# Decoder layer with block attention, memory attention, spatial gating and layer norm

A Trainium2 kernel in Tile, and a series of changes to it. Each change is traced through the code, then its result is given.

The kernel splits activations and weights into `F32R` high and low parts with `split` and multiplies the parts on TensorE, accumulating in the PSUM tags `acc` and `sps` (3 + 3 banks); `aux` (2 banks) takes the attention products, the mixing of the spatial gate and the transposes. Memory values and keys come first. Then the generator `classic` (gates, attention heads, branch projections) is interleaved with `s_stream`, which forms eight 256 × 2048 × 1024 products by seven block products each. Intermediate results are spilled to DRAM tiles and loaded again on the `nc.sync` queue. `step` takes the callbacks waiting in `late`, advances one generator and then runs them, so an `acc` or `sps` result of `classic` or `s_stream` is evacuated one step after its last matmul, and `tick` advances the stages in `pending`. The end of the kernel projects with `w_o`, adds the scaled residual and normalises each token block; semaphores and slot waits follow from the recorded accesses to each tile.

## The inputs

The reference program's inputs, by name, type and shape:

~~~text
x: float32 [1, 256, 2048]
mem: float32 [1, 256, 2048]
w_in: float32 [2048, 15360]
w_mem_k: float32 [2048, 1024]
w_mem_v: float32 [2048, 1024]
w_s: float32 [8, 128, 128]
b_s: float32 [8, 128]
ln_v_g: float32 [1024]
ln_v_b: float32 [1024]
w_branch_attn: float32 [1024, 2048]
w_branch_sgu: float32 [1024, 2048]
w_branch_mem: float32 [1024, 2048]
w_out: float32 [2048, 2048]
ln_g: float32 [2048]
ln_b: float32 [2048]
~~~

## The kernel

This version passes the check below.

~~~python
from contextlib import ExitStack
import concourse.bass as bass
import concourse.tile as tile
from concourse import mybir
from concourse.masks import make_identity
from concourse._compat import with_exitstack
F32 = mybir.dt.float32
F32R = mybir.dt.float32r
AF = mybir.ActivationFunctionType
ALU = mybir.AluOpType
AX = mybir.AxisListType
P = 128
D = 2048
S = 256
W = 1024
KT = D // P
NH = 8
MH = 4
ALPHA = 2.0 ** 0.25
EPS = 1e-5
MASKED = -3.0e38
@with_exitstack
def decoder_layer(ctx, tc, xT, memT, x_tok, w_st, w_mv, w_mk, w_zc, w_qc, w_za, w_qk, w_ug, w_zg,
                  w_br, w_o, w_sT, sgu_bc, ln_g, ln_b, out):
    nc = tc.nc
    const = ctx.enter_context(tc.tile_pool(name="const", bufs=1))
    big = ctx.enter_context(tc.tile_pool(name="big", bufs=1))
    wts = ctx.enter_context(tc.tile_pool(name="wts", bufs=1))
    work = ctx.enter_context(tc.tile_pool(name="work", bufs=2))
    dram = ctx.enter_context(tc.tile_pool(name="dram", bufs=1, space=bass.MemoryType.DRAM))
    psum = ctx.enter_context(tc.tile_pool(name="psum", bufs=1, space=bass.MemoryType.PSUM))
    def w1(name, shape=(P, S)):
        return work.tile(list(shape), F32, tag="w1", name=name, bufs=8)
    def w2(name, shape=(P, 512)):
        return work.tile(list(shape), F32, tag="w2", name=name, bufs=6)
    def spill(name, shape, dt=F32):
        return dram.tile(list(shape), dt, tag=name, name=name)
    def new_acc(name):
        return psum.tile([P, 512], F32, tag="acc", name=name, bufs=3)
    def new_sps(name):
        return psum.tile([P, 512], F32, tag="sps", name=name, bufs=3)
    def new_aux(name, shape):
        return psum.tile(list(shape), F32, tag="aux", name=name, bufs=2)
    def split(hi, lo, v):
        nc.scalar.activation(hi, v, AF.Copy)
        nc.vector.tensor_tensor(lo, v, hi.bitcast(F32), op=ALU.subtract)
    late, pending = [], []
    def step(run):
        old = late[:]
        del late[:]
        run()
        for fn in old:
            fn()
    def tick():
        for item in list(pending):
            item.pop(0)()
            if not item:
                pending.remove(item)
    def flush():
        while late:
            step(lambda: None)
        while pending:
            tick()
    chunks, held_at = [], {}
    raw, ready, act_raw = {}, [], {}
    ptr = {"load": 0, "half": 0}
    hold = {}
    def load_chunk(i):
        t = wts.tile([P, 2, 1024], F32, tag="raw", name=f"raw{i}", bufs=2)
        raw[i] = t
        if i < 8:
            a = w2(f"mraw{i}", (P, 2, S))
            act_raw[i] = a
            if i == 0:
                for kk in range(2):
                    nc.sync.dma_start(a[:, kk], memT[:, kk])
                    for c in (slice(0, 512), slice(512, 1024)):
                        nc.sync.dma_start(t[:, kk, c], chunks[i][:, kk, c])
                return
            nc.sync.dma_start(a, memT[:, 2 * i:2 * i + 2, :])
        for h in range(2) if i < 4 else (slice(0, 2),):
            nc.sync.dma_start(t[:, h], chunks[i][:, h])
    def prep_half():
        i, h = divmod(ptr["half"], 2)
        while ptr["load"] <= min(i + 1, len(chunks) - 1):
            load_chunk(ptr["load"])
            ptr["load"] += 1
        ptr["half"] += 1
        if i in held_at:
            hi, lo = held_at[i](h)
            split(hi, lo, raw[i][:, h].rearrange("p (k c) -> p k c", c=S))
        else:
            hi = wts.tile([P, 1024], F32R, tag="hi", name=f"hi{i}_{h}", bufs=3)
            lo = wts.tile([P, 1024], F32R, tag="lo", name=f"lo{i}_{h}", bufs=3)
            n = 512 if i == 0 else 1024
            for c in range(0, 1024, n):
                split(hi[:, c:c + n], lo[:, c:c + n], raw[i][:, h, c:c + n])
            ready.append((hi, lo))
        if h == 1:
            del raw[i]
            if ptr["load"] < len(chunks) and ptr["load"] <= i + 2:
                load_chunk(ptr["load"])
                ptr["load"] += 1
    def c_half(ahead=2):
        while len(ready) < ahead + 1 and ptr["half"] < 2 * len(chunks):
            prep_half()
        return ready.pop(0)
    for w in (w_mv, w_mk, w_zc, w_qc):
        chunks += [w[j] for j in range(8)]
    chunks += [w_br[2 * 8 + j] for j in range(8)]
    chunks += [w_za[j] for j in range(8)]
    chunks += [w_qk[j] for j in range(16)]
    chunks += [w_br[j] for j in range(8)]
    chunks += [w_ug[j] for j in range(8)]
    chunks += [w_zg[j] for j in range(8)]
    chunks += [w_br[8 + j] for j in range(8)]
    def held(i, kh):
        def dst(h):
            k0 = 8 * kh + 4 * h
            if not hold:
                hold[0] = big.tile([P, KT, 2 * S], F32R, tag="hl", name="hold")
                hold[1] = [wts.tile([P, 4, 2 * S], F32R, tag=("rA", "rB")[q % 2], name=f"hold{q}",
                                    bufs=(2, 4)[q % 2]) for q in range(4)]
            t = hold[0][:, k0:k0 + 4] if i == 0 else hold[1][k0 // 4]
            return t[:, :, 0:S], t[:, :, S:2 * S]
        return dst
    for j in range(16):
        if j >= 12:
            pass
        chunks.append(w_o[j])
        if j in (4, 7, 10, 13):
            held_at[len(chunks) - 1] = held(*divmod((4, 7, 10, 13).index(j), 2))
    chunks = [c.rearrange("p (h f) -> p h f", h=2) for c in chunks]
    def channels_mm(ps, x, hi, lo, first, last):
        nc.tensor.matmul(ps, hi, x, start=first, stop=False)
        nc.tensor.matmul(ps[:, S:2 * S], lo, x[:, 0:S], start=False, stop=last)
    def channel_tile(xs, name, fin):
        ps = new_acc(name)
        for h in range(2):
            hi, lo = c_half()
            for k in range(8):
                c = slice(k * P, (k + 1) * P)
                channels_mm(ps, xs(8 * h + k), hi[:, c], lo[:, c], h == 0 and k == 0, h == 1 and k == 7)
            if h == 1:
                def done():
                    fin(ps)
                    tick()
                late.append(done)
            yield
    def joined(out_ap, ps, name):
        lo = w1(f"{name}l")
        nc.scalar.activation(lo, ps[:, S:2 * S], AF.Copy)
        nc.vector.tensor_tensor(out_ap, ps[:, 0:S], lo, op=ALU.add)
    def rstd_of(mv, n, name):
        v = work.tile([P, n], F32, tag="rs_v", name=f"{name}v")
        r = work.tile([P, n], F32, tag="rs_r", name=f"{name}r")
        t = work.tile([P, n], F32, tag="rs_t", name=f"{name}t")
        nc.vector.tensor_scalar(v, mv[:, :, 1], EPS, None, op0=ALU.add)
        nc.scalar.activation(r, v, AF.Sqrt)
        nc.vector.reciprocal(r, r)
        nc.vector.tensor_tensor(t, r, r, op=ALU.mult)
        nc.vector.tensor_tensor(t, t, v, op=ALU.mult)
        nc.vector.tensor_scalar(t, t, -0.5, 1.5, op0=ALU.mult, op1=ALU.add)
        nc.vector.tensor_tensor(r, r, t, op=ALU.mult)
        return r
    zero = const.tile([P, P], F32, name="zero")
    nc.vector.memset(zero, 0.0)
    warm = new_aux("warm", (P, P))
    for i in range(8):
        nc.tensor.matmul(warm, zero, zero, start=True, stop=True)
    ident = const.tile([P, P], F32, name="ident")
    make_identity(nc, ident)
    mask = const.tile([P, 384], F32, name="mask")
    nc.gpsimd.memset(mask, 0.0)
    for c0 in (0, 256):
        nc.gpsimd.affine_select(out=mask[:, c0:c0 + P], in_=mask[:, c0:c0 + P], compare_op=ALU.is_ge,
                                fill=MASKED, base=0, pattern=[[-1, P]], channel_multiplier=1)
    xhl = big.tile([P, KT, 2 * S], F32R, tag="hl", name="xhl")
    xT_v = xT.rearrange("p (f g k) s -> g p f k s", f=2, g=2)
    xhl_v = xhl.rearrange("p (f g k) s -> g p f k s", f=2, g=2)
    xf_d = {(f, g): spill(f"xf{f}_{g}", (P, 4, 2 * P)) for f in (1, 2, 3, 4) for g in range(2)}
    def x_stages():
        X, F = {}, {}
        def load(g):
            def go():
                X[g] = wts.tile([P, 2, 4, S], F32, tag="rB", name=f"X{g}", bufs=4)
                nc.sync.dma_start(X[g], xT_v[g])
            return go
        def parts(g, f):
            return lambda: split(xhl_v[g][:, f, :, 0:S], xhl_v[g][:, f, :, S:2 * S], X[g][:, f])
        def sums(g):
            def go():
                F[g] = wts.tile([P, 4, 4, P], F32, tag="rA", name=f"F{g}", bufs=2)
                a11, a12 = (X[g][:, f, :, 0:P] for f in range(2))
                a21, a22 = (X[g][:, f, :, P:S] for f in range(2))
                s1, s2, s3, s4 = (F[g][:, i] for i in range(4))
                nc.vector.tensor_tensor(s1, a21, a22, op=ALU.add)
                nc.vector.tensor_tensor(s2, s1, a11, op=ALU.subtract)
                nc.vector.tensor_tensor(s3, a11, a21, op=ALU.subtract)
                nc.vector.tensor_tensor(s4, a12, s2, op=ALU.subtract)
            return go
        def sum_parts(g, i):
            def go():
                t = wts.tile([P, 4, 2 * P], F32R, tag="xsf", name=f"xw{g}{i}", bufs=3)
                split(t[:, :, 0:P], t[:, :, P:2 * P], F[g][:, i])
                late.append(lambda: nc.sync.dma_start(xf_d[i + 1, g], t.bitcast(F32)))
            return go
        return ([load(0), load(1)], [fn for g in range(2) for fn in
                                     [parts(g, 0), parts(g, 1), sums(g)] + [sum_parts(g, i) for i in range(4)]])
    x_loads, x_work = x_stages()
    UNITS = 8
    PRODUCTS = ("M1", "M5", "M6", "M3", "M7", "M4", "M2")
    FORM = {"M5": 1, "M6": 2, "M3": 4, "M7": 3}
    rt, shl, xsf, sp = {}, {}, {}, {}
    def s_load(u, blk, h):
        if u >= UNITS:
            return
        tag, bufs = ("rA", 2) if blk == 0 else ("rB", 4)
        t = wts.tile([P, 2048], F32, tag=tag, name=f"b{blk}_{u}_{h}", bufs=bufs)
        nc.sync.dma_start(t, w_st[u, blk, h])
        rt[u, blk, h] = t
    B11, B12, B22, B21 = range(4)
    def s_prep(s):
        u, r = divmod(s, 14)
        if u >= UNITS:
            return
        p, h = divmod(r, 2)
        p = PRODUCTS[p]
        if p in FORM:
            t = wts.tile([P, 4, 2 * P], F32R, tag="xsf", name=f"xf{s}", bufs=3)
            nc.sync.dma_start(t.bitcast(F32), xf_d[FORM[p], h])
            xsf[s] = t
        b = lambda blk: rt[u, blk, h]
        sub = lambda o, x, y: nc.vector.tensor_tensor(o, x, y, op=ALU.subtract)
        src = {"M1": B11, "M5": B11, "M6": B11, "M4": B11, "M3": B22, "M7": B12, "M2": B21}[p]
        if p == "M5":
            sub(b(B11), b(B12), b(B11))
        elif p == "M6":
            sub(b(B11), b(B22), b(B11))
        elif p == "M4":
            sub(b(B11), b(B21), b(B11))
        hi = wts.tile([P, 2048], F32R, tag="shl", name=f"sh{s}", bufs=4)
        lo = wts.tile([P, 2048], F32R, tag="shl", name=f"sl{s}", bufs=4)
        split(hi, lo, b(src))
        shl[s] = (hi, lo)
        if p == "M3":
            sub(b(B12), b(B22), b(B12))
            s_load(u, B21, h)
        elif p == "M7":
            s_load(u + 1, B12, h)
        elif p == "M4":
            s_load(u + 1, B11, h)
        elif p == "M2":
            s_load(u + 1, B22, h)
    def snap(name):
        return work.tile([P, 512], F32, tag="snap", name=name, bufs=5)
    def s_stream(finish):
        bank, kept = {}, {}
        def keep(name, ps):
            kept[name] = snap(name)
            nc.scalar.activation(kept[name], ps, AF.Copy)
        def result(u, t, n, ps, name):
            r = kept[name]
            nc.vector.tensor_tensor(r, ps, r, op=ALU.add)
            finish(u, t, n, r)
        def evacuate(u, p):
            if p == "M1":
                keep(f"k1_{u}", bank["b"])
            elif p == "M5":
                keep(f"k5_{u}", bank["d"])
            elif p == "M6":
                keep(f"k6_{u}", bank["b"])
            elif p == "M3":
                result(u, 0, 1, bank["d"], f"k6_{u}")
            elif p == "M7":
                keep(f"k7_{u}", bank["b"])
                result(u, 1, 1, bank["b"], f"k5_{u}")
            elif p == "M4":
                result(u, 1, 0, bank["c"], f"k7_{u}")
            else:
                result(u, 0, 0, bank["a"], f"k1_{u}")
        BANK = {"M1": "b", "M6": "b", "M7": "b", "M5": "d", "M3": "d", "M4": "c", "M2": "a"}
        for s in range(14 * UNITS):
            u, r = divmod(s, 14)
            p, h = divmod(r, 2)
            p = PRODUCTS[p]
            if h == 0 and p in ("M1", "M5", "M4", "M2"):
                bank[BANK[p]] = new_sps(f"s{p}_{u}")
            ps = bank[BANK[p]]
            hi, lo = shl.pop(s)
            for kk in range(4):
                k = 4 * h + kk
                if p in FORM:
                    ah, al = xsf[s][:, kk, 0:P], xsf[s][:, kk, P:2 * P]
                else:
                    k += 0 if p == "M1" else 8
                    t = P if p == "M4" else 0
                    ah, al = xhl[:, k, t:t + P], xhl[:, k, S + t:S + t + P]
                c = slice(kk * 512, (kk + 1) * 512)
                first = h == 0 and kk == 0 and p in ("M1", "M5", "M4", "M2")
                last = h == 1 and kk == 3
                nc.tensor.matmul(ps, ah, hi[:, c], start=first, stop=False, skip_group_check=True)
                nc.tensor.matmul(ps, ah, lo[:, c], start=False, stop=False, skip_group_check=True)
                nc.tensor.matmul(ps, al, hi[:, c], start=False, stop=last, skip_group_check=True)
            xsf.pop(s, None)
            s_prep(s + 2)
            if h == 1:
                late.append(lambda u=u, p=p: evacuate(u, p))
            yield
    memhl = [wts.tile([P, 4, 2 * S], F32R, tag="shl", name=f"memhl{q}", bufs=4) for q in range(4)]
    mem_k = lambda k: memhl[k // 4][:, k % 4, :]
    x_k = lambda k: xhl[:, k, :]
    mv_d = {(t, n): spill(f"mv{t}{n}", (P, 512)) for t in range(2) for n in range(2)}
    mk_d = [spill(f"mk{j}", (P, S)) for j in range(8)]
    def store(dst, src):
        late.append(lambda: nc.sync.dma_start(dst, src))
    def mem_values():
        ps = [[new_acc(f"mv{t}{n}") if t + n < 2 else new_sps(f"mv{t}{n}") for n in range(2)] for t in range(2)]
        for kp in range(8):
            if kp == 0:
                load_chunk(0)
                ptr["load"] = 1
            a = act_raw.pop(kp)
            n = 1 if kp == 0 else 2
            for c in range(0, 2, n):
                k = 2 * kp + c
                d = memhl[k // 4][:, k % 4:k % 4 + n]
                split(d[:, :, 0:S], d[:, :, S:2 * S], a[:, c:c + n])
            for kk in range(2):
                k = 2 * kp + kk
                hi, lo = c_half(1 if k == 0 else 2)
                xh, xl = ([mem_k(k)[:, o + t * P:o + (t + 1) * P] for t in range(2)] for o in (0, S))
                for t in range(2):
                    for lhs, rhs in ((xh[t], hi), (xh[t], lo), (xl[t], hi)):
                        for n in range(2):
                            nc.tensor.matmul(ps[t][n], lhs, rhs[:, n * 512:(n + 1) * 512],
                                             start=(k == 0 and rhs is hi and lhs is xh[t]),
                                             stop=(k == KT - 1 and lhs is xl[t]))
                if kp in (5, 6) and kk == 0:
                    x_loads[kp - 5]()
                yield
        def evacuate():
            for t in range(2):
                for n in range(2):
                    v = w2(f"mvs{t}{n}")
                    if n:
                        nc.scalar.activation(v, ps[t][n], AF.Copy)
                    else:
                        nc.vector.tensor_copy(v, ps[t][n])
                    store(mv_d[t, n], v)
        late.append(evacuate)
    def mem_keys():
        for j in range(8):
            def fin(ps, j=j):
                v = w1(f"mk{j}")
                joined(v, ps, f"mk{j}")
                store(mk_d[j], v)
            yield from channel_tile(mem_k, f"mk{j}", fin)
    def run(gen):
        left = [True]
        def go():
            left[0] = next(gen, "end") != "end"
        while left[0]:
            step(go)
            yield
    for _ in run(mem_values()):
        pass
    for i, _ in enumerate(run(mem_keys())):
        if i >= 1 and x_work:
            x_work.pop(0)()
    while x_work:
        x_work.pop(0)()
        step(lambda: None)
    for blk in (B11, B12, B22):
        for h in range(2):
            s_load(0, blk, h)
    s_prep(0)
    s_prep(1)
    yhl = {}
    def new_y(b):
        yhl[b] = big.tile([P, NH, 2 * S], F32R, tag="y", name=f"yhl{b}")
    def put_y(b, j, y):
        split(yhl[b][:, j, 0:S], yhl[b][:, j, S:2 * S], y)
    def gate_tiles(w, func, d):
        for j in range(8):
            def fin(ps, j=j):
                v = w1(f"{w}{j}")
                joined(v, ps, f"{w}{j}")
                nc.scalar.activation(v, v, func)
                store(d[j], v)
            yield from channel_tile(x_k, f"{w}{j}", fin)
    szc_d, sza_d, gu_d = ([spill(f"{n}{j}", (P, S)) for j in range(8)] for n in ("szc", "sza", "gu"))
    MSC = float(2 * P) ** -0.5
    def mem_head(h, q):
        st = {}
        def fetch():
            st["k"] = w2(f"mkh{h}", (P, 2, S))
            st["v"] = w2(f"mvh{h}", (P, 2, S))
            for kk in range(2):
                nc.sync.dma_start(st["k"][:, kk], mk_d[2 * h + kk])
            for t in range(2):
                nc.sync.dma_start(st["v"][:, t], mv_d[t, h // 2][:, (h % 2) * S:(h % 2 + 1) * S])
        def scores():
            ps = new_aux(f"ms{h}", (P, 2, S))
            for t in range(2):
                for kk in range(2):
                    nc.tensor.matmul(ps[:, t], q[kk][:, t * P:(t + 1) * P], st["k"][:, kk],
                                     start=(t == 0 and kk == 0), stop=(t == 1 and kk == 1), skip_group_check=True)
            mx = work.tile([P, 2], F32, tag="mx", name=f"mmx{h}")
            sm = work.tile([P, 2], F32, tag="sm", name=f"msm{h}")
            nc.vector.tensor_reduce(mx, ps, axis=AX.X, op=ALU.max)
            nc.vector.tensor_scalar(mx, mx, -MSC, None, op0=ALU.mult)
            p = w2(f"mp{h}", (P, 2, S))
            for t in range(2):
                nc.scalar.activation(p[:, t], ps[:, t], AF.Exp, bias=mx[:, t:t + 1], scale=MSC,
                                     accum_out=sm[:, t:t + 1])
            nc.vector.reciprocal(sm, sm)
            for t in range(2):
                nc.vector.tensor_scalar(p[:, t], p[:, t], sm[:, t:t + 1], None, op0=ALU.mult)
            st["p"] = p
        def transposes():
            ps = new_aux(f"mpt{h}", (P, 2, S))
            for mi in range(2):
                for t in range(2):
                    nc.tensor.transpose(ps[:, mi, t * P:(t + 1) * P], st["p"][:, t, mi * P:(mi + 1) * P], ident)
            st["pt"] = w2(f"mptT{h}", (P, 2, S))
            nc.scalar.activation(st["pt"], ps, AF.Copy)
            st["z"] = [w1(f"szc{h}{dt}") for dt in range(2)]
            for dt in range(2):
                nc.sync.dma_start(st["z"][dt], szc_d[2 * h + dt])
        def values():
            ps = new_aux(f"mo{h}", (P, 2, S))
            for dt in range(2):
                for mi in range(2):
                    nc.tensor.matmul(ps[:, dt], st["v"][:, mi, dt * P:(dt + 1) * P], st["pt"][:, mi],
                                     start=(dt == 0 and mi == 0), stop=(dt == 1 and mi == 1), skip_group_check=True)
            for dt in range(2):
                y = st["z"][dt]
                nc.vector.tensor_tensor(y, ps[:, dt], y, op=ALU.mult)
                put_y(2, 2 * h + dt, y)
        return fetch, [scores, transposes, values]
    def mem_attention():
        for h in range(MH):
            q = [w1(f"qc{h}{kk}") for kk in range(2)]
            fetch, stages = mem_head(h, q)
            fetch()
            for kk in range(2):
                def fin(ps, kk=kk, q=q):
                    joined(q[kk], ps, f"qc{h}{kk}")
                yield from channel_tile(x_k, f"qc{h}_{kk}", fin)
            late.append(lambda stages=stages: pending.append(stages))
    SC = float(P) ** -0.5
    va_d = {(t, n): spill(f"va{t}{n}", (P, 512)) for t in range(2) for n in range(2)}
    def moba_head(h, q, k):
        st = {}
        def scores():
            ps = new_aux(f"s{h}", (P, 384))
            nc.tensor.matmul(ps[:, 0:P], q[:, 0:P], k[:, 0:P], start=True, stop=False, skip_group_check=True)
            nc.tensor.matmul(ps[:, P:384], q[:, P:S], k, start=False, stop=True, skip_group_check=True)
            p = w2(f"p{h}", (P, 384))
            nc.vector.scalar_tensor_tensor(p, ps, SC, mask, op0=ALU.mult, op1=ALU.add)
            mx = work.tile([P, 2], F32, tag="mx", name=f"mx{h}")
            sm = work.tile([P, 2], F32, tag="sm", name=f"sm{h}")
            for i, sl in enumerate((slice(0, P), slice(P, 384))):
                nc.vector.tensor_reduce(mx[:, i:i + 1], p[:, sl], axis=AX.X, op=ALU.max, negate=True)
            for i, sl in enumerate((slice(0, P), slice(P, 384))):
                nc.scalar.activation(p[:, sl], p[:, sl], AF.Exp, bias=mx[:, i:i + 1], scale=1.0,
                                     accum_out=sm[:, i:i + 1])
            nc.vector.reciprocal(sm, sm)
            for i, sl in enumerate((slice(0, P), slice(P, 384))):
                nc.vector.tensor_scalar(p[:, sl], p[:, sl], sm[:, i:i + 1], None, op0=ALU.mult)
            st["p"] = p
            st["v"], st["z"] = w1(f"vah{h}", (P, 2, P)), w1(f"sza{h}")
            for t in range(2):
                nc.sync.dma_start(st["v"][:, t], va_d[t, h // 4][:, (h % 4) * P:(h % 4 + 1) * P])
            nc.sync.dma_start(st["z"], sza_d[h])
        def transposes():
            ps = new_aux(f"pt{h}", (P, 384))
            for i in range(3):
                nc.tensor.transpose(ps[:, i * P:(i + 1) * P], st["p"][:, i * P:(i + 1) * P], ident)
            st["pt"] = w2(f"ptT{h}", (P, 384))
            nc.scalar.activation(st["pt"], ps, AF.Copy)
        def values():
            ps = new_aux(f"o{h}", (P, S))
            nc.tensor.matmul(ps, st["v"][:, 0], st["pt"][:, 0:S], start=True, stop=False, skip_group_check=True)
            nc.tensor.matmul(ps[:, P:S], st["v"][:, 1], st["pt"][:, S:384], start=False, stop=True,
                             skip_group_check=True)
            y = st["z"]
            nc.vector.tensor_tensor(y, ps, y, op=ALU.mult)
            put_y(0, h, y)
        return [scores, transposes, values]
    def block_attention():
        for h in range(NH):
            q, k = w1(f"qT{h}"), w1(f"kT{h}")
            for t, n in ((q, "q"), (k, "k")):
                def fin(ps, t=t, n=n):
                    joined(t, ps, f"{n}{h}")
                yield from channel_tile(x_k, f"{n}{h}", fin)
            late.append(lambda h=h, q=q, k=k: pending.append(moba_head(h, q, k)))
    vg = [None]
    vstat = {}
    def sgu_norm():
        v = vg[0]
        vst = work.tile([P, 2, 2, 6], F32, tag="vst", name="vst")
        vmv = work.tile([P, 2, 2], F32, tag="vmv", name="vmv")
        def first():
            for t in range(2):
                for n in range(2):
                    c = slice(n * 512, (n + 1) * 512)
                    nc.scalar.activation(v[:, t, c], v[:, t, c], AF.Gelu_apprx_tanh)
                    nc.vector.bn_stats(vst[:, t, n], v[:, t, c])
        def second():
            for t in range(2):
                nc.vector.bn_aggr(vmv[:, t], vst[:, t].rearrange("p a b -> p (a b)"))
            vr = rstd_of(vmv, 2, "vg")
            for t in range(2):
                nc.vector.tensor_scalar(v[:, t], v[:, t], vmv[:, t, 0:1], vr[:, t:t + 1], op0=ALU.subtract,
                                        op1=ALU.mult)
        return [first, second]
    def sgu_gate(j):
        st = {}
        def fetch():
            st["c"] = w2(f"sc{j}", (P, 3, P))
            st["w"] = w1(f"ws{j}", (P, P))
            st["u"] = w1(f"gu{j}")
            nc.sync.dma_start(st["c"], sgu_bc[j].partition_broadcast(P))
            nc.sync.dma_start(st["w"], w_sT[:, j * P:(j + 1) * P])
            nc.sync.dma_start(st["u"], gu_d[j])
            nc.gpsimd.affine_select(out=st["w"], in_=st["w"], compare_op=ALU.is_ge,
                                    fill=0.0, base=0, pattern=[[1, P]], channel_multiplier=-1)
        def scale():
            v = vg[0][:, :, j * P:(j + 1) * P]
            for i, op in ((0, ALU.mult), (1, ALU.add)):
                nc.vector.tensor_tensor(v, v, st["c"][:, i][:, None, :].to_broadcast([P, 2, P]), op=op)
        def mix(z):
            ps = new_aux(f"mix{j}", (P, 2, P))
            for c in range(2):
                nc.tensor.matmul(ps[:, c], vg[0][:, c, j * P:(j + 1) * P], st["w"], start=(c == 0), stop=(c == 1),
                                 skip_group_check=True)
            m = w1(f"m{j}", (P, 2, P))
            nc.vector.tensor_tensor(m, ps, st["c"][:, 2][:, None, :].to_broadcast([P, 2, P]), op=ALU.add)
            m2 = m.rearrange("p c t -> p (c t)")
            nc.vector.tensor_tensor(m2, m2, st["u"], op=ALU.mult)
            nc.vector.tensor_tensor(m2, m2, z, op=ALU.mult)
            put_y(1, j, m2)
        return fetch, scale, mix
    def gating():
        for j in range(8):
            fetch, scale, mix = sgu_gate(j)
            fetch()
            def fin(ps, j=j, scale=scale, mix=mix):
                scale()
                z = w1(f"zg{j}")
                joined(z, ps, f"zg{j}")
                nc.scalar.activation(z, z, AF.Silu)
                pending.append([lambda: None, lambda: mix(z)])
            yield from channel_tile(x_k, f"zg{j}", fin)
    gl_d = {(b, t, n): spill(f"gl{b}{t}{n}", (P, 512)) for b in range(3) for t in range(2) for n in range(4)}
    mc_d = {(i, t, n): spill(f"mc{i}{t}{n}", (P, 512)) for i in range(2) for t in range(2) for n in range(4)}
    mhl = []
    def gated_branch(b, order):
        for n in range(4):
            ps = [new_acc(f"b{b}_{n}{t}") for t in range(2)]
            g, prev = {}, {}
            for t in range(2):
                g[t] = w2(f"sg{b}{t}{n}")
                nc.sync.dma_start(g[t], gl_d[b, t, n])
                nc.scalar.activation(g[t], g[t], AF.Sigmoid)
            for half in range(4):
                hi, lo = c_half()
                for kk in range(2):
                    k = 2 * half + kk
                    c = slice(kk * 512, (kk + 1) * 512)
                    for t in range(2):
                        yh, yl = (yhl[b][:, k, o + t * P:o + (t + 1) * P] for o in (0, S))
                        nc.tensor.matmul(ps[t], yh, hi[:, c], start=(k == 0), stop=False)
                        nc.tensor.matmul(ps[t], yh, lo[:, c], start=False, stop=False)
                        nc.tensor.matmul(ps[t], yl, hi[:, c], start=False, stop=(k == 7))
                if half == 3:
                    late.append(lambda n=n, ps=ps, g=g: gated(b, order, n, ps, g))
                yield
    def gated(b, order, n, ps, g):
        for t in range(2):
            if order:
                prev = w2(f"mp{b}{t}{n}")
                nc.sync.dma_start(prev, mc_d[order - 1, t, n])
            nc.vector.tensor_tensor(g[t], ps[t], g[t], op=ALU.mult)
            if order:
                nc.vector.tensor_tensor(g[t], g[t], prev, op=ALU.add)
            if order < 2:
                store(mc_d[order, t, n], g[t])
            else:
                pending.append([lambda t=t: merged(n, t, g[t])])
        tick()
    def merged(n, t, m):
        if t == 0:
            mhl.append(wts.tile([P, 4, 2 * S], F32R, tag="shl", name=f"mhl{n}", bufs=4))
        ps = new_aux(f"mT{n}{t}", (P, 4, P))
        for i in range(4):
            nc.tensor.transpose(ps[:, i], m[:, i * P:(i + 1) * P], ident)
        split(mhl[n][:, :, t * P:(t + 1) * P], mhl[n][:, :, S + t * P:S + (t + 1) * P], ps)
    def s_finish(u, t, n, r):
        if u in GATES:
            b, half = GATES[u]
            store(gl_d[b, t, 2 * half + n], r)
        elif u == 2:
            store(va_d[t, n], r)
        else:
            if vg[0] is None:
                vg[0] = big.tile([P, 2, W], F32, tag="vg", name="vg")
            nc.scalar.activation(vg[0][:, t, n * 512:(n + 1) * 512], r, AF.Copy)
            if (t, n) == (0, 0):
                pending.append(sgu_norm())
    GATES = {0: (2, 0), 1: (2, 1), 3: (0, 0), 4: (0, 1), 6: (1, 0), 7: (1, 1)}
    def classic():
        yield from gate_tiles("zc", AF.Silu, szc_d)
        new_y(2)
        yield from mem_attention()
        yield from drain()
        yield from gated_branch(2, 0)
        yield from gate_tiles("za", AF.Silu, sza_d)
        new_y(0)
        yield from block_attention()
        yield from drain()
        yield from gated_branch(0, 1)
        yield from gate_tiles("ug", AF.Gelu_apprx_tanh, gu_d)
        new_y(1)
        yield from gating()
        yield from drain()
        yield from gated_branch(1, 2)
    def drain():
        yield None
        while pending:
            tick()
            yield None
    C_STEPS, S_STEPS = 160, 14 * UNITS
    LEAD, TAIL = 2, 14
    cs, ss = classic(), s_stream(s_finish)
    done_c = done_s = 0
    for _ in run(cs):
        done_c += 1
        while done_s < S_STEPS and done_s * (C_STEPS - LEAD - TAIL) < (done_c - LEAD) * S_STEPS:
            step(lambda: next(ss))
            done_s += 1
    flush()
    xres = big.tile([P, 2, D], F32, tag="y", name="xres")
    nc.sync.dma_start(xres, x_tok.rearrange("t p d -> p t d"))
    g_bc = wts.tile([P, D], F32, tag="rB", name="g_bc", bufs=4)
    nc.sync.dma_start(g_bc, ln_g.partition_broadcast(P))
    b_bc = wts.tile([P, D], F32, tag="rB", name="b_bc", bufs=4)
    nc.sync.dma_start(b_bc, ln_b.partition_broadcast(P))
    fst = work.tile([P, 2, 8, 6], F32, tag="fst", name="fst", bufs=1)
    def out_mm(ps, t, k, hi, lo, n, first, last):
        m = mhl[k // 4][:, k % 4]
        mh, ml = m[:, t * P:(t + 1) * P], m[:, S + t * P:S + (t + 1) * P]
        nc.tensor.matmul(ps[:, 0:n], mh, hi, start=first, stop=False)
        nc.tensor.matmul(ps[:, 0:n], mh, lo, start=False, stop=False)
        nc.tensor.matmul(ps[:, 0:n], ml, hi, start=False, stop=last)
    def residual(ps, t, c0, n):
        r = xres[:, t, c0:c0 + n]
        nc.vector.scalar_tensor_tensor(r, r, ALPHA, ps[:, 0:n], op0=ALU.mult, op1=ALU.add)
        for c in range(c0, c0 + n, 256):
            nc.vector.bn_stats(fst[:, t, c // 256], xres[:, t, c:c + 256])
    def normalise(t):
        mv2 = work.tile([P, 1, 2], F32, tag="fmv", name=f"fmv{t}")
        nc.vector.bn_aggr(mv2[:, 0], fst[:, t].rearrange("p a b -> p (a b)"))
        rs = rstd_of(mv2, 1, f"f{t}")
        for c0, n in ((0, 512), (512, 512), (1024, 512), (1536, 256), (1792, 256)):
            c = slice(c0, c0 + n)
            r = xres[:, t, c]
            nc.vector.scalar_tensor_tensor(r, r, mv2[:, 0, 0:1], g_bc[:, c], op0=ALU.subtract, op1=ALU.mult)
            nc.vector.scalar_tensor_tensor(r, r, rs[:, 0:1], b_bc[:, c], op0=ALU.mult, op1=ALU.add)
            nc.sync.dma_start(out[t, :, c], r)
    for n in range(3):
        ps = [new_acc(f"o{n}_{t}") for t in range(2)]
        for kq in range(8):
            hi, lo = c_half()
            for kk in range(2):
                k = 2 * kq + kk
                c = slice(kk * 512, (kk + 1) * 512)
                for t in range(2):
                    out_mm(ps[t], t, k, hi[:, c], lo[:, c], 512, k == 0, k == KT - 1)
        for t in range(2):
            residual(ps[t], t, n * 512, 512)
    for t in range(2):
        for i, c0 in enumerate((1536, 1792)):
            ps = new_sps(f"o{3 + i}_{t}")
            for k in range(KT):
                v = hold[0][:, k] if i == 0 else hold[1][k // 4][:, k % 4]
                out_mm(ps, t, k, v[:, 0:S], v[:, S:2 * S], S, k == 0, k == KT - 1)
            residual(ps, t, c0, S)
        normalise(t)
_ARGS = ['xT', 'memT', 'x_tok', 'w_st', 'w_mv', 'w_mk', 'w_zc', 'w_qc', 'w_za', 'w_qk', 'w_ug', 'w_zg',
         'w_br', 'w_o', 'w_sT', 'sgu_bc', 'ln_g', 'ln_b']
def _layout(inputs):
    import numpy as np
    a = {n: np.asarray(v) for n, v in inputs.items()}
    def act_t(v):
        return v[0].T.reshape(KT, P, S).transpose(1, 0, 2)
    def stat(w):
        k, n = w.shape
        return w.reshape(k // P, P, n // P, P).transpose(2, 1, 0, 3).reshape(n // P, P, k)
    def mov(w):
        return w.reshape(8, 2, P, W).transpose(0, 2, 1, 3).reshape(8, P, 2 * W)
    def blocks(w):
        b = w.reshape(2, 2, 4, P, 2, 512).transpose(0, 4, 1, 3, 2, 5).reshape(2, 2, 2, P, D)
        return np.stack([b[0, 0], b[0, 1], b[1, 1], b[1, 0]])
    w_in = a["w_in"]
    col = lambda i, n=W: w_in[:, i * W:i * W + n]
    q, k = stat(col(0)), stat(col(1))
    br = [a[n].reshape(2, 4, P, 4, 512).transpose(3, 0, 2, 1, 4).reshape(8, P, D)
          for n in ("w_branch_attn", "w_branch_sgu", "w_branch_mem")]
    wide = a["w_out"][:, :1536].reshape(4, 4, P, 3, 512).transpose(3, 0, 2, 1, 4).reshape(12, P, D)
    narrow = a["w_out"][:, 1536:].reshape(2, 8, P, 2, S).transpose(3, 0, 2, 1, 4).reshape(4, P, D)
    w_o = [wide[:4], narrow[:1], wide[4:6], narrow[1:2], wide[6:8], narrow[2:3], wide[8:10], narrow[3:], wide[10:]]
    gate = lambda b, half: col(9 + 2 * b + half)
    return {
        "xT": act_t(a["x"]),
        "memT": act_t(a["mem"]),
        "x_tok": a["x"].reshape(2, P, D),
        "w_st": np.stack([blocks(w) for w in (gate(2, 0), gate(2, 1), col(2), gate(0, 0), gate(0, 1), col(5),
                                              gate(1, 0), gate(1, 1))]),
        "w_mv": mov(a["w_mem_v"]),
        "w_mk": stat(a["w_mem_k"]),
        "w_zc": stat(col(8)),
        "w_qc": stat(col(7)),
        "w_za": stat(col(3)),
        "w_qk": np.stack([q, k], 1).reshape(16, P, D),
        "w_ug": stat(col(4)),
        "w_zg": stat(col(6)),
        "w_br": np.concatenate(br, 0),
        "w_o": np.concatenate(w_o, 0),
        "w_sT": a["w_s"].transpose(2, 0, 1).reshape(P, W),
        "sgu_bc": np.stack([v.reshape(8, P) for v in (a["ln_v_g"], a["ln_v_b"], a["b_s"])], 1),
        "ln_g": a["ln_g"],
        "ln_b": a["ln_b"],
    }
def kernel(**inputs):
    import numpy as _np
    import concourse.bacc as _bacc
    import concourse.tile as _tile
    from concourse import mybir as _mybir
    from concourse.bass_utils import run_bass_kernel_spmd as _run
    nc = _bacc.Bacc("TRN2", target_bir_lowering=False, num_devices=1, dynamic_dma_scratch_size=1024)
    laid = _layout(inputs)
    arrays, args = {}, []
    for name in _ARGS:
        v = _np.ascontiguousarray(laid[name])
        arrays[f"in_{name}_dram"] = v
        args.append(nc.dram_tensor(f"in_{name}_dram", v.shape, _mybir.dt.from_np(v.dtype), kind="ExternalInput").ap())
    args.append(nc.dram_tensor("out_0_dram", (2, P, D), F32, kind="ExternalOutput").ap())
    with _tile.TileContext(nc, schedule_with_timeline_sim=True) as tc:
        decoder_layer(tc, *args)
    r = _run(nc, [arrays], core_ids=[0])
    return _np.asarray(r.results[0]["out_0_dram"]).reshape(1, S, D)
~~~

## The check

Each version is built for the chip and then run in the instruction-level simulator with its race detector on. The run must end, and the outputs must be finite and agree with the reference within bounds. A version can fail by a data race (a PSUM bank conflict among them), a semaphore race, a deadlock, NaN or inf, wrong values, a read of memory that it has not written, or a refusal by the build. The simulator fills memory that was never written with NaN and refuses most reads of bytes that still belong to an earlier tile. Tile gives a tile its slot at its first write; tiles of one tag take their slots in the order in which the code first writes them, while other ready work may be reordered; a deadlock over slots is found when the kernel is built.

## Change 1, to the kernel above

~~~diff
--- before.py
+++ after.py
@@ -228,7 +228,7 @@
         p = PRODUCTS[p]
         if p in FORM:
             t = wts.tile([P, 4, 2 * P], F32R, tag="xsf", name=f"xf{s}", bufs=3)
-            nc.sync.dma_start(t.bitcast(F32), xf_d[FORM[p], h])
+            nc.sync.dma_start(t, xf_d[FORM[p], h])
             xsf[s] = t
         b = lambda blk: rt[u, blk, h]
         sub = lambda o, x, y: nc.vector.tensor_tensor(o, x, y, op=ALU.subtract)
~~~

The load of the stored activation sums in `s_prep` passes the `F32R` tile `t` straight to `nc.sync.dma_start`, without its `F32` bitcast. Two things are to be checked: whether a copy from the `F32` buffer `xf_d` into an `F32R` destination is one that the `nc.sync` queue can carry, and whether `xsf[s]` receives the exact bits that `sum_parts` stored.

`t` is made with dtype `F32R`, and `xf_d[FORM[p], h]` comes from `spill`, whose default is `dt=F32`. The edited line is issued on `nc.sync`, a hardware descriptor queue. The Trainium skill, page "DMA: Bandwidth & Descriptors", gives casts during a DMA to GpSimd's queue alone and says that the build enforces this. It also says that a float32r source is read as float32, so that a float32r destination always casts. This copy goes from float32 to float32r, so `nc.sync` cannot carry it.

The line is met early. `s_prep(0)` and `s_prep(1)` are `M1`, which is not in `FORM`. The first step of `s_stream` calls `s_prep(s + 2)` with s = 0; `divmod(2, 14)` gives r = 2, hence `M5` with h = 0, and the load names `xf_d[1, 0]`.

On the second place, `sum_parts` stores through `t.bitcast(F32)`, so the buffer is due 4 × 256 unchanged words per partition. None of them reaches `xsf[2]`, because the build refuses the load that would bring them.

Verdict: the build refuses it.

Result: the version was refused by the build.

~~~text
ValueError: only gpsimd can initiate dmas that cast (dtypes that differ, or float32r to float32r), but attempted to cast in_=AP(tensor=Tile(name='xf1_0_97', shape=VecI64([128, 4, 256]), dtype=dt.float32, base_partition=0, manual_sbuf_range=None, manual_base_name=None, donated_from=None), offset=0, ap=[[1024, 128], [256, 4], [1, 256]], const_val=None, runtime_checks=(), dep_tracking_offset=None) to out=AP(tensor=Tile(name='xf2_1076', shape=VecI64([128, 4, 256]), dtype=dt.float32r, base_partition=0, manual_sbuf_range=None, manual_base_name=None, donated_from=None), offset=0, ap=[[1024, 128], [256, 4], [1, 256]], const_val=None, runtime_checks=(), dep_tracking_offset=None)
  line 51, in step: run()
  line 643, in <lambda>: step(lambda: next(ss))
  line 306, in s_stream: s_prep(s + 2)
  line 231, in s_prep: nc.sync.dma_start(t, xf_d[FORM[p], h])
~~~

## Change 2, to the kernel above

~~~diff
--- before.py
+++ after.py
@@ -203,7 +203,7 @@
             def go():
                 t = wts.tile([P, 4, 2 * P], F32R, tag="xsf", name=f"xw{g}{i}", bufs=3)
                 split(t[:, :, 0:P], t[:, :, P:2 * P], F[g][:, i])
-                late.append(lambda: nc.sync.dma_start(xf_d[i + 1, g], t.bitcast(F32)))
+                late.append(lambda: nc.sync.dma_start(xf_d[i + 1, g], t))
             return go
         return ([load(0), load(1)], [fn for g in range(2) for fn in
                                      [parts(g, 0), parts(g, 1), sums(g)] + [sum_parts(g, i) for i in range(4)]])
~~~

The store of the split activation sums in `sum_parts` passes the `F32R` tile `t` as the DMA source, without its `F32` bitcast. Two things are to be checked: whether a copy from an `F32R` source into the `F32` buffer `xf_d` is one that the `nc.sync` queue can carry, and whether `xf_d` holds both halves of `t` bit for bit when `s_prep` loads them.

In `sum_parts`, `t` is an `F32R` tile of `[P, 4, 2 * P]`, and `xf_d[i + 1, g]` is an `F32` buffer of the same shape from `spill`. The two ends of the copy now differ in dtype. The Trainium skill, page "DMA: Bandwidth & Descriptors", counts a source dtype unlike the destination dtype as a cast, allows casts only from GpSimd and says that this is enforced at build time. Its remark that a float32r source is read as float32 does not exempt this copy: the pair of dtypes still differs, and the queue is `nc.sync`.

The store is deferred. The loop over `run(mem_keys())` pops `x_work` from i = 1: two `parts`, then `sums`, then at i = 4 the first `sum_parts`, which appends the lambda to `late`. The next `step` runs it and issues the store to `xf_d[1, 0]`.

The reader, `s_prep`, loads with `t.bitcast(F32)`, float32 on both sides, so its line is legal. The high and low halves it expects are never stored, because the build stops at the writer.

Verdict: the build refuses it.

Result: the version was refused by the build.

~~~text
ValueError: only gpsimd can initiate dmas that cast (dtypes that differ, or float32r to float32r), but attempted to cast in_=AP(tensor=Tile(name='xw00_597', shape=VecI64([128, 4, 256]), dtype=dt.float32r, base_partition=0, manual_sbuf_range=None, manual_base_name=None, donated_from=None), offset=0, ap=[[1024, 128], [256, 4], [1, 256]], const_val=None, runtime_checks=(), dep_tracking_offset=None) to out=AP(tensor=Tile(name='xf1_0_97', shape=VecI64([128, 4, 256]), dtype=dt.float32, base_partition=0, manual_sbuf_range=None, manual_base_name=None, donated_from=None), offset=0, ap=[[1024, 128], [256, 4], [1, 256]], const_val=None, runtime_checks=(), dep_tracking_offset=None)
  line 368, in decoder_layer: for i, _ in enumerate(run(mem_keys())):
  line 364, in run: step(go)
  line 53, in step: fn()
[cut]
~~~

## Change 3, to the kernel above

~~~diff
--- before.py
+++ after.py
@@ -357,11 +357,11 @@
                 store(mk_d[j], v)
             yield from channel_tile(mem_k, f"mk{j}", fin)
     def run(gen):
-        left = [True]
-        def go():
-            left[0] = next(gen, "end") != "end"
-        while left[0]:
-            step(go)
+        while True:
+            try:
+                step(lambda: next(gen))
+            except StopIteration:
+                return
             yield
     for _ in run(mem_values()):
         pass
@@ -637,7 +637,13 @@
     LEAD, TAIL = 2, 14
     cs, ss = classic(), s_stream(s_finish)
     done_c = done_s = 0
-    for _ in run(cs):
+    more = True
+    while more:
+        def one():
+            global_more[0] = next(cs, "end")
+        global_more = [None]
+        step(one)
+        more = global_more[0] != "end"
         done_c += 1
         while done_s < S_STEPS and done_s * (C_STEPS - LEAD - TAIL) < (done_c - LEAD) * S_STEPS:
             step(lambda: next(ss))
~~~

The helper `run` now ends on a caught `StopIteration`, and the main loop steps `cs` itself through `one` and `global_more`. Two things are to be checked: whether every callback that `step` removes from `late` still runs when `next(gen)` raises, and whether `done_c` still counts enough steps for `ss` to be driven through all `S_STEPS`.

`step` copies `late` to `old`, empties `late` with `del late[:]`, calls `run()` and only then runs each `fn` in `old`. An exception out of `run()` therefore loses all of `old`. For `mem_values`, `old` is empty in the seventeenth call, and `evacuate`, appended inside that call, stays in `late`. `mem_keys` yields 16 times; before the sixteenth yield `channel_tile` appends `done` for j = 7. The seventeenth `next(gen)` raises `StopIteration` while `old` holds that `done`.

So `fin` for j = 7 is dropped, and with it `store(mk_d[j], v)`. `mem_head` for h = 3 still loads `mk_d[2 * h + kk]` with kk = 1, which is `mk_d[7]`. All its 128 × 256 elements are unwritten, and the simulator's NaN fill is read as a key.

The count is intact. `one` uses `next(cs, "end")`, and `done_c` rises after every step. The last `ss` step needs 111 * 144 < (done_c - 2) * 112, true from `done_c` = 145, and `classic` yields 160 times outside `drain`.

Verdict: it produces NaN or inf.

Result: the version produced NaN or inf.

~~~text
NonfiniteError: mk7_120 has 32768 nan elements, 100%
~~~

## Change 4, to the kernel above

~~~diff
--- before.py
+++ after.py
@@ -202,7 +202,7 @@
         def sum_parts(g, i):
             def go():
                 t = wts.tile([P, 4, 2 * P], F32R, tag="xsf", name=f"xw{g}{i}", bufs=3)
-                split(t[:, :, 0:P], t[:, :, P:2 * P], F[g][:, i])
+                split(t[:, :, 0:P], t[:, :, P:2 * P], F[g][i])
                 late.append(lambda: nc.sync.dma_start(xf_d[i + 1, g], t.bitcast(F32)))
             return go
         return ([load(0), load(1)], [fn for g in range(2) for fn in
@@ -220,6 +220,15 @@
         nc.sync.dma_start(t, w_st[u, blk, h])
         rt[u, blk, h] = t
     B11, B12, B22, B21 = range(4)
+    def s_sum(s):
+        u, r = divmod(s, 14)
+        if u >= UNITS:
+            return
+        p, h = divmod(r, 2)
+        other = {"M5": B12, "M6": B22, "M4": B21}.get(PRODUCTS[p])
+        if other is not None:
+            o = rt[u, B11, h]
+            nc.vector.tensor_tensor(o, rt[u, other, h], o, op=ALU.subtract)
     def s_prep(s):
         u, r = divmod(s, 14)
         if u >= UNITS:
@@ -233,12 +242,6 @@
         b = lambda blk: rt[u, blk, h]
         sub = lambda o, x, y: nc.vector.tensor_tensor(o, x, y, op=ALU.subtract)
         src = {"M1": B11, "M5": B11, "M6": B11, "M4": B11, "M3": B22, "M7": B12, "M2": B21}[p]
-        if p == "M5":
-            sub(b(B11), b(B12), b(B11))
-        elif p == "M6":
-            sub(b(B11), b(B22), b(B11))
-        elif p == "M4":
-            sub(b(B11), b(B21), b(B11))
         hi = wts.tile([P, 2048], F32R, tag="shl", name=f"sh{s}", bufs=4)
         lo = wts.tile([P, 2048], F32R, tag="shl", name=f"sl{s}", bufs=4)
         split(hi, lo, b(src))
~~~

The change indexes the sums as `F[g][i]` in `sum_parts`, takes the `B11` subtractions out of `s_prep`, and defines `s_sum` with those subtractions. Two things are to be checked: whether `F[g][i]` selects sum `i` on all partitions in the shape of the halves of `t`, and whether `rt[u, B11, h]` holds the required difference when `s_prep` splits it for `M5`, `M6` and `M4`.

`F[g]` is a tile of `[P, 4, 4, P]`: partition, sum, k and column. `sums` addresses sum i as `F[g][:, i]`. A lone index applies to dim 0, the partition, so `F[g][i]` is the row of one partition, shaped [4, 4, 128] with a leading dim of 4. `split` passes it to `nc.scalar.activation(hi, v, AF.Copy)`, where `hi` is `t[:, :, 0:P]`, shaped [128, 4, 128]. The input offers 4 partitions and 2,048 elements for an output of 128 partitions and 65,536 elements, so the build refuses the instruction. The loop over `run(mem_keys())` reaches it at i = 4, after two `parts` and one `sums`.

The second place holds another fault. The callers run `s_prep(0)`, `s_prep(1)` and `s_prep(s + 2)`, and `s_prep` now goes from `src` straight to `split(hi, lo, b(src))`; the change adds `s_sum` as a definition only. `M5`, `M6` and `M4` would multiply by `B11` as loaded, giving wrong products. That would show in values when the program runs, and the build ends earlier, in `sum_parts`.

Verdict: the build refuses it.

Result: the version was refused by the build.

~~~text
AssertionError: activation partition size mismatch: AP[0] has 128 partitions, AP[1] has 4 partitions
  line 756, in kernel: decoder_layer(tc, *args)
  line 373, in decoder_layer: x_work.pop(0)()
  line 205, in go: split(t[:, :, 0:P], t[:, :, P:2 * P], F[g][i])
  line 45, in split: nc.scalar.activation(hi, v, AF.Copy)
~~~

## Change 5, to the kernel above

~~~diff
--- before.py
+++ after.py
@@ -655,7 +655,7 @@
         mh, ml = m[:, t * P:(t + 1) * P], m[:, S + t * P:S + (t + 1) * P]
         nc.tensor.matmul(ps[:, 0:n], mh, hi, start=first, stop=False)
         nc.tensor.matmul(ps[:, 0:n], mh, lo, start=False, stop=False)
-        nc.tensor.matmul(ps[:, 0:n], ml, hi, start=False, stop=last)
+        return nc.tensor.matmul(ps[:, 0:n], ml, hi, start=False, stop=last)
     def residual(ps, t, c0, n):
         r = xres[:, t, c0:c0 + n]
         nc.vector.scalar_tensor_tensor(r, r, ALPHA, ps[:, 0:n], op0=ALU.mult, op1=ALU.add)
@@ -665,7 +665,19 @@
         mv2 = work.tile([P, 1, 2], F32, tag="fmv", name=f"fmv{t}")
         nc.vector.bn_aggr(mv2[:, 0], fst[:, t].rearrange("p a b -> p (a b)"))
         rs = rstd_of(mv2, 1, f"f{t}")
-        for c0, n in ((0, 512), (512, 512), (1024, 512), (1536, 256), (1792, 256)):
+        if t == 1:
+            nm = work.tile([P, 1], F32, tag="nm", name="nm")
+            nc.vector.scalar_tensor_tensor(nm, mv2[:, 0, 0:1], -1.0, rs, op0=ALU.mult, op1=ALU.mult)
+            dr, dm = w1("diag_r", (P, P)), w1("diag_m", (P, P))
+            nc.vector.tensor_scalar(dr, ident, rs[:, 0:1], None, op0=ALU.mult)
+            nc.vector.tensor_scalar(dm, ident, nm[:, 0:1], None, op0=ALU.mult)
+            for i in range(2):
+                c = slice(i * 512, (i + 1) * 512)
+                nc.tensor.matmul(rest[i][0], dr, rest[i][1], start=False, stop=False, skip_group_check=True)
+                nc.tensor.matmul(rest[i][0], dm, g_bc[:, c], start=False, stop=True, skip_group_check=True)
+                nc.scalar.activation(xres[:, t, c], rest[i][0], AF.Copy)
+                nc.sync.dma_start(out[t, :, c], xres[:, t, c])
+        for c0, n in ((0, 512), (512, 512), (1024, 512), (1536, 256), (1792, 256))[2 * t:]:
             c = slice(c0, c0 + n)
             r = xres[:, t, c]
             nc.vector.scalar_tensor_tensor(r, r, mv2[:, 0, 0:1], g_bc[:, c], op0=ALU.subtract, op1=ALU.mult)
@@ -682,13 +694,24 @@
                     out_mm(ps[t], t, k, hi[:, c], lo[:, c], 512, k == 0, k == KT - 1)
         for t in range(2):
             residual(ps[t], t, n * 512, 512)
+    rest = []
+    for i in range(2):
+        c = slice(i * 512, (i + 1) * 512)
+        rest.append((new_aux(f"rest{i}", (P, 512)), w2(f"rg{i}")))
+        nc.tensor.matmul(rest[i][0], ident, b_bc[:, c], start=True, stop=False, skip_group_check=True)
+        nc.vector.tensor_tensor(rest[i][1], xres[:, 1, c], g_bc[:, c], op=ALU.mult)
     for t in range(2):
         for i, c0 in enumerate((1536, 1792)):
             ps = new_sps(f"o{3 + i}_{t}")
             for k in range(KT):
                 v = hold[0][:, k] if i == 0 else hold[1][k // 4][:, k % 4]
-                out_mm(ps, t, k, v[:, 0:S], v[:, S:2 * S], S, k == 0, k == KT - 1)
+                mm = out_mm(ps, t, k, v[:, 0:S], v[:, S:2 * S], S, k == 0, k == KT - 1)
             residual(ps, t, c0, S)
+        if t == 1:
+            idle = new_sps("idle")
+            with tc.issue_after(mm.ins):
+                for _ in range(9):
+                    nc.tensor.matmul(idle[:, 0:P], zero, zero, start=True, stop=True)
         normalise(t)
 _ARGS = ['xT', 'memT', 'x_tok', 'w_st', 'w_mv', 'w_mk', 'w_zc', 'w_qc', 'w_za', 'w_qk', 'w_ug', 'w_zg',
          'w_br', 'w_o', 'w_sT', 'sgu_bc', 'ln_g', 'ln_b']
~~~

For `t == 1`, the first 1024 output columns are now normalised by diagonal matmuls accumulated in PSUM, with nine `idle` matmuls placed after the last projection matmul. Two things are to be checked: whether `rest[i][0]` keeps the `b_bc` product until the `dr` and `dm` matmuls add to it, and whether `rest`, `rg` and `idle` obtain slots of their tags without a circular wait.

`rest[i][0]` is `(P, 512)` in float32, a whole 2 KiB bank, and `aux` has two slots, one per half. The `ident` matmul with `start=True` writes `b_bc[:, c]` to all 512 columns. The projection and `idle` matmuls that follow write `sps` banks. The Trainium skill, page "PSUM — Partial Sum Buffer", states that a starting matmul clears written bits in its own bank only, and that one without the flag adds where bits are set. So `dr` adds rs·x·g and `dm` adds −mean·rs·g to b. `rg0` and `rg1` read `xres` after `residual` for n = 0 and 1, and `[2 * t:]` leaves columns 1024 onward to VectorE.

Both `aux` slots come free when `split` has read the last `mT` tiles. `rg0` and `rg1` need two of six `w2` slots, the diagonals two of eight `w1` slots. Three `sps` slots serve `o3_0`, `o4_0`, `o3_1`, `o4_1` and `idle`: `o4_1` waits for the `residual` of `o3_0`, `idle` for that of `o4_0`. Neither `residual`, nor `mm`, depends on `idle`, so no circle forms.

Verdict: it passes the check.

Result: the version passed the check.
